# A change to a kernel

A Trainium2 kernel in raw Bass. Each change is traced through the code before it is run; then its result is given, and at the end why.

## The inputs

From the reference program:

~~~python
D_MODEL = 1024
BATCH = 1
SEQ = 512
DEPTH = 1
DEC_BATCH = 8
DEC_SEQ = 8
PAST_LEN = 4096
PAGE_SIZE = 128
PLE_DIM = 256
MIX_WIDTH = D_MODEL
MLSTM_WIDTH = MIX_WIDTH // 2
MLSTM_HEADS = 4
MLSTM_DH = MLSTM_WIDTH // MLSTM_HEADS
MLSTM_CHUNK = 64
POOL_WIDTH = MIX_WIDTH - MLSTM_WIDTH
POOL_WINDOWS = (2, 4, 8, 16)
POOL_GROUPS = len(POOL_WINDOWS)
POOL_GDIM = POOL_WIDTH // POOL_GROUPS
POOL_BUF = max(POOL_WINDOWS) - 1
IN_COLS = 4 * MLSTM_WIDTH + 2 * MLSTM_HEADS + POOL_WIDTH
N_EXPERTS = 64
TOP_K = 8
N_EXPERT_GROUPS = 8
TOPK_GROUPS = 4
EXPERT_FF = 256
SHARED_FF = 256
ROUTED_SCALE = 2.5
MOE_BLOCK = 1024
NORM_EPS = 1e-6
kernel_name = "hymba_mlstm_pool_moe_ple_step"
~~~

The reference program's inputs, by name, type and shape:

~~~text
x_prompt: float32 [1, 512, 1024]
x_sample: float32 [8, 8, 1024]
p_prompt: float32 [1, 1, 512, 256]
p_sample: float32 [1, 8, 8, 256]
state_C: float32 [1, 8, 4, 128, 128]
state_n: float32 [1, 8, 4, 128]
state_m: float32 [1, 8, 4]
state_pool: float32 [1, 8, 15, 512]
norm_mix_g: float32 [1, 1024]
w_in: float32 [1, 1024, 2568]
b_igate: float32 [1, 4]
b_fgate: float32 [1, 4]
head_norm_g: float32 [1, 512]
w_pool: float32 [1, 4, 128, 128]
pool_scale: float32 [1, 512]
w_out: float32 [1, 1024, 1024]
norm_ffn_g: float32 [1, 1024]
router_w: float32 [1, 1024, 64]
router_bias: float32 [1, 64]
ex_w1: float32 [1, 64, 1024, 256]
ex_w3: float32 [1, 64, 1024, 256]
ex_w2: float32 [1, 64, 256, 1024]
sh_w1: float32 [1, 1024, 256]
sh_w3: float32 [1, 1024, 256]
sh_w2: float32 [1, 256, 1024]
norm_ple_g: float32 [1, 1024]
w_ple_gate: float32 [1, 1024, 1024]
w_ple_proj: float32 [1, 256, 1024]
final_norm_g: float32 [1024]
~~~

## The kernel

This version passes the check below. Parts that the changes do not touch are left out, as marked.

~~~python
from contextlib import ExitStack
import concourse.bass as bass
from concourse import mybir
F32 = mybir.dt.float32
I32 = mybir.dt.int32
BF16 = mybir.dt.bfloat16
ALU = mybir.AluOpType
ACT = mybir.ActivationFunctionType
AX = mybir.AxisListType
P = 128
EPS = 1e-6
NEG = -1e30
# ... lines 13 to 15 left out
def psum_groups(NT, H, KH):
# ... lines 17 to 26 left out
        if i >= 1:
            g += [(("mix", i - 1, n), "s") for n in range(2)]
    g += [(("pp",), "s"), (("ps",), "s"), (("nat",), "v")]
    for h in range(H):
        g += [(("S", h, j), "v") for j in range(4)]
        g += [(("o", h), "s")]
        if h == 0:
            g += [(("o", NT - 1), "s")]
        g += [(("num", h, i), "s") for i in range(4)]
    g += [(("n0",), "v"), (("Ms", 0), "v"), (("Ms", 1), "v"), (("Ss",), "v")]
    def halves(key, i, e):
        return [((key, i, n), e) for n in range(1 if i == NT - 1 else 2)]
    def turned(i):
        return [(("x2T", i, 0), "v"), (("x2T", i, 1), "s")]
    def state(h):
        return [(("C", h, c), "v") for c in range(3)]
    g += [(("kn", 0), "v"), (("kn", 1), "v"), (("kns",), "s"), (("nS",), "s")]
    g += [(("Cp", 0), "s"), (("Cp", 1), "s"), (("kn", 2), "v"), (("haT", 0), "v")]
    g += [(("kn", 3), "v"), (("Cp", 2), "s"), (("wo", 0, 0), "v"), (("haT", 1), "v")]
    g += [(("wo", 0, 1), "v"), (("Cp", 3), "s"), (("haT", 2), "v")]
    g += [(("wo", 1, 0), "v")] + turned(0) + [(("haT", 3), "v"), (("wo", 1, 1), "v")] + state(0) + [(("r", 0), "s")]
    g += [(("wo", 2, 0), "v")] + turned(1) + [(("haT", 4), "v")] + state(1)
    g += [(("wo", 2, 1), "v")] + state(2) + [(("r", 1), "s")]
# ... lines 50 to 58 stand in the diff
    for a in range(4):
        g += halves("pj", tail[a], "s")
    g += [(("ysum",), "v"), (("pj", tail[4], 0), "s")] + norm3(0)
    g += [(("pj", tail[4], 1), "s"), (("gt", tail[0], 0), "s")] + norm3(1)
    for a in range(1, NT):
        g += [(("gt", tail[a], 0), "s")] + norm3(a + 1) + [(("gt", tail[a], 1), "s")]
    return g
def tail_order(NT):
    return [NT - 1] + list(range(NT - 1))
def expert_steps(kinds):
    steps, p = [], 0
    for kind in kinds:
        if kind == "S":
            steps.append(("S", (p,), 0))
            p += 1
        elif kind == "Q":
            steps.append(("Q", (p, p + 1), 0))
            p += 2
        else:
            steps += [("P", (p, p + 1), 0), ("P", (p + 2, p + 1), 1), ("P", (p + 3, p + 1), 2)]
            p += 4
    return steps
def decoder_step(nc, x_prompt, x_sample, p_prompt, p_sample, state_C, state_n, state_m, state_pool,
# ... lines 82 to 86 left out
    _, SEQ, DM = x_prompt.shape
    NB, DS, _ = x_sample.shape
    H = state_C.shape[2]
    NE = ex_w1.shape[1]
# ... lines 91 to 93 left out
    NP_ = SEQ // P
    NT = NP_ + 1
# ... lines 96 to 99 left out
    KT = DM // P
    MW = H * P
    DE = P + 1
    ROWS = [P] * NP_ + [NS]
# ... lines 104 to 110 left out
    AHEAD = 6
# ... lines 112 to 116 left out
    FIXED = 5
# ... lines 118 to 142 left out
    with ctx:
# ... lines 144 to 154 left out
        xT = sb("xT", [P, KT, T])
        mixpj = sb("mixpj", [P, NT * DM])
        mixT = mixpj[:, 0:KT * T].rearrange("p (c t) -> p c t", t=T)
        proj = mixpj[:, :].rearrange("p (i n) -> p i n", n=DM)
        ring = sb("ring", [P, 2, KT * 512])
# ... lines 160 to 163 left out
        ident = sb("ident", [P, P])
        tri = sb("tri", [P, P])
        before = sb("before", [P, P], BF16)
# ... lines 167 to 181 left out
        g3 = small[:, 12:12 + KT]
        g1 = small[:, 20:20 + KT]
        g1_row = sb("g1_row", [KT, P])
# ... lines 185 to 191 left out
        arena = sb("arena", [P, ARENA])
# ... lines 193 to 217 left out
        wg = over(pt_at, KT * 36).rearrange("p (c n) -> p c n", n=36)
# ... lines 219 to 261 left out
        WORDS = 2 * KT * FF
# ... lines 263 to 268 left out
        NC = 5 * NT
# ... lines 270 to 275 left out
        tquo = table[:, :, NT:2 * NT]
        tpick = table[:, :, 2 * NT:NC].bitcast(BF16).rearrange("p e (i c) -> p e i c", c=6)
        xg = [ex(DM) for _ in range(2)]
        lower = ex(NG * NG).rearrange("p (a b) -> p a b", b=NG)
        top = ex(NT * K).rearrange("p (i k) -> p i k", k=K)
        ids, key_col, rank_col = (ex(1)[0:NE, :] for _ in range(3))
        revs = ex(NE)[0:NE, :]
        sh_at = anat_at - 2 * KT * FF
        assert used["experts"] <= sh_at and sh_at >= nb_at + H * DE
        og = [arena[:, sh_at + DM * k:sh_at + DM * k + DM] for k in range(2)]
        sw13 = arena[:, sh_at:anat_at].rearrange("p (w c f) -> p w c f", w=2, f=FF)
        ex(anat_at - used["experts"])
        hs = ex(FF)
        hh = ex(FF)
        hu = ex(FF)
        hT = ex(2 * P).rearrange("p (c t) -> p c t", t=P)
        cols = [ex(NC) for _ in range(2)]
        match32 = [ex(NT * P // 2).bitcast(BF16).rearrange("p (i q j) -> p i q j", q=4, j=32) for _ in range(2)]
        inq = [ex(NT * 4).rearrange("p (i a) -> p i a", a=4) for _ in range(2)]
        valq = [ex(NT * 4 * 6 // 2).bitcast(BF16).rearrange("p (i a c) -> p i a c", a=4, c=6) for _ in range(2)]
        picked = ex(4 * 6).rearrange("p (a c) -> p a c", c=6)
        colsx = ex(NC)
        matchx_raw = ex(NT * P // 2)
        matchx = matchx_raw.bitcast(BF16).rearrange("p (i q j) -> p i q j", q=4, j=32)
        rank_row, keys = (ex(NE)[0:NE, :] for _ in range(2))
        hits_raw = ex(NE)
        hits = hits_raw[0:NE, :]
        inqx = hits_raw[:, 0:NT * 3].rearrange("p (i a) -> p i a", a=3)
        valqx = hits_raw[:, NT * 3:NT * 3 + NT * 3 * 6 // 2].bitcast(BF16).rearrange("p (i a c) -> p i a c", a=3, c=6)
        np_k, np_c = keys[0:1, :].bitcast(I32), rank_row[0:1, :]
        rank_i, rev_i = (matchx_raw[0:NE, NE * k:NE * k + NE].bitcast(I32) for k in range(2))
        id_i = matchx_raw[0:NE, 2 * NE:2 * NE + 1].bitcast(I32)
        selb = ex(NT * NE // 2).bitcast(BF16).rearrange("p (i e) -> p i e", e=NE)
        sc_, bi_, t1_ = (g_a[:, NT * NE * k:NT * NE * (k + 1)].rearrange("p (i e) -> p i e", e=NE) for k in range(3))
        place_i, quo_i, mod_i = (t.bitcast(I32) for t in (sc_, bi_, t1_))
        rbias = g_a[:, 3 * NT * NE:3 * NT * NE + NE]
        sw2 = arena[:, sh_at + 2 * DM:sh_at + 4 * DM].rearrange("p (c n) -> p c n", n=DM)
        ptile = [xg[1][:, PLE * i:PLE * i + PLE] for i in range(NP_)] + [xgT_raw[:, 0:PLE]]
        sel_at = DM // 2
        t2_, sel_, gt_ = (xgT_raw[:, sel_at + NT * NE * k:sel_at + NT * NE * (k + 1)].rearrange("p (i e) -> p i e", e=NE)
                          for k in range(3))
        gs_ = xgT_raw[:, sel_at + 3 * NT * NE:sel_at + 3 * NT * NE + 8 * NT * NG].rearrange(
            "p (k i g) -> p k i g", i=NT, g=NG)
        assert sel_at + 3 * NT * NE + 8 * NT * NG <= 2 * DM and KT * (T + NE) <= NT * DM
        assert xgT_at + sel_at >= v_at and xgT_at + 2 * DM <= nb_at and NP_ * PLE <= DM and PLE <= sel_at
        hTs = [mixpj[:, WORDS + 2 * P * i:WORDS + 2 * P * (i + 1)] for i in range(3)] + [
            xT_flat[:, WORDS:WORDS + 2 * P], mixpj[:, WORDS + 6 * P:WORDS + 6 * P + 2 * NS]]
        hTs = [t.rearrange("p (c t) -> p c t", c=2) for t in hTs]
        rw = mixpj[:, KT * T:KT * T + KT * NE].rearrange("p (c e) -> p c e", e=NE)
        QS = NB * (NS + DS)
        qws = [xT_flat[:, QS * h:QS * h + QS] for h in range(H)]
        qwd = xT_flat[:, 0:H * QS].rearrange("p (h b s) -> p h b s", h=H, s=NS + DS)[:, :, :, 0:DS]
        w_pj = arena[:, sh_at + 2 * DM:sh_at + 4 * DM].rearrange("p (c h n) -> p c h n", c=2, h=2)
        pTp = g_a[:, 0:2 * SEQ].rearrange("p (c t) -> p c t", t=SEQ)
        pTs = pTs_raw[:, :].rearrange("p (c t) -> p c t", t=NS)
        def pT(i):
            return pTp[:, :, P * i:P * i + P] if i < NP_ else pTs
        place32 = [c[:, 0:NT] for c in cols]
        placeq = [c[:, NT:2 * NT] for c in cols]
        pick6 = [c[:, 2 * NT:NC].bitcast(BF16).rearrange("p (i c) -> p i c", i=NT) for c in cols]
        xs2 = [over(k_at + DM * b, DM) for b in range(2)]
        gsig = xg
# ... lines 338 to 353 left out
        s_keys, s_quo, s_table = sem("s_keys"), sem("s_quo"), sem("s_table")
# ... lines 355 to 359 left out
        filled = sem("filled")
# ... lines 361 to 374 left out
        s_sh, s_sh2, s_p, s_rt = sem("s_sh"), sem("s_sh2"), sem("s_p"), sem("s_rt")
# ... lines 376 to 384 left out
        s_order, s_weigh, s_split = sem("s_order"), sem("s_weigh"), sem("s_split")
# ... lines 386 to 398 left out
        dve_step, act_step, pool_step = sem("dve_step"), sem("act_step"), sem("pool_step")
        GROUPS = psum_groups(NT, H, KT)
# ... lines 401 to 405 left out
        def free_bank(pe, *key):
            g = AT[key]
            if g >= 8:
                e, n = ORD[GROUPS[g - 8][0]]
                pe.wait_ge(drained[e], n)
            return bank[g % 8]
# ... lines 412 to 458 left out
        def _(sp):
# ... lines 460 to 500 left out
            sp.dma_start(rbias, bc(router_bias[0])).then_inc(s_rt, 16)
# ... lines 502 to 553 left out
            def load13(k, e):
                for w, src in enumerate((ex_w1, ex_w3)):
                    sp.dma_start(w13[k][:, w],
                                 src[0, bass.ds(e, 1)].rearrange("a (p c) f -> p (a c) f", c=KT)).then_inc(s_w13[k], 16)
# ... lines 558 to 560 left out
            def expert(m):
                return sp.value_load(order[0:1, bass.ds(m, 1)], min_val=0, max_val=NE - 1)
# ... lines 563 to 570 left out
            for i in range(NP_):
                sp.dma_start(ptile[i], p_prompt[0, 0, P * i:P * i + P, :]).then_inc(s_p, 16)
            sp.dma_start(ptile[NP_][0:NS, :], p_sample[0].rearrange("b t n -> (b t) n")).then_inc(s_p, 16)
# ... lines 574 to 577 left out
            for p in (1, 2, 4, 3):
                if home(p) == 3:
                    after(sp, "sh", NP_ - 1)
# ... lines 581 to 583 left out
            sp.wait_ge(s_order, 2)
            sp.wait_ge(s_np, 1)
            passes = sp.value_load(np_i[0:1, 0:1], min_val=1, max_val=PASSES)
            def half_pass(done, place, stop):
                e = {}
                for n in range(HS + 1):
                    now = [p for p in REFILL[n] if p < stop] if n < HS else []
                    then = [p for p in REFILL[n - 1] if p < stop] if n else []
                    for p in now:
                        e[p] = expert(place(p))
# ... lines 594 to 641 left out
        def _(pool):
            n_step = [0]
            def link(ins):
                n_step[0] += 1
                ins.then_inc(pool_step, 1)
                pool.wait_ge(pool_step, n_step[0])
            pool.memset(wg, 0.0).then_inc(s_const, 1)
            pool.memset(neg_half, -0.5)
            link(pool.memset(ident[:, :], 0.0))
            pool.affine_select(out=ident[:, :], in_=ident[:, :], compare_op=ALU.not_equal, fill=1.0, base=0,
# ... lines 652 to 673 left out
            for i in range(NT):
# ... lines 675 to 677 left out
                pool.tensor_scalar(diag[0:r, i, 0:r], ident[0:r, 0:r], rstd[0:r, i:i + 1], None, ALU.mult
# ... lines 679 to 779 left out
            def split(n, i0, i1, e0, e1):
                pool.wait_ge(s_weigh, n)
                gates = gt_[:, i0:i1, e0:e1]
                parts = [tpick[:, e0:e1, i0:i1, c].rearrange("p e i -> p i e") for c in range(2, 6)]
                pool.tensor_copy(parts[0], t2_[:, i0:i1, e0:e1])
                for k in range(3):
                    ins = pool.tensor_copy(parts[k + 1], gates)
                    if k < 2:
                        link(ins)
                        link(pool.tensor_tensor(gates, gates, parts[k + 1], ALU.subtract))
                ins.then_inc(s_split, 1)
            split(1, 0, 2, 0, NE)
# ... lines 792 to 797 left out
            pool.tensor_copy(tpick[:, :, :, 0], partf[:, :].unsqueeze(1).to_broadcast([P, TE, NT]))
            pool.tensor_copy(tpick[:, :, :, 1], tilef[:, :].unsqueeze(1).to_broadcast([P, TE, NT]))
            link(pool.memset(xg[0], 0.0))
            RANKS = {"S": FIXED - 1, "P": 4, "Q": NE - HP // 16 * 6}
# ... lines 802 to 806 left out
                    run = 4 if what == "P" else len(ps)
                    at = min(ps)
                    ins = pool.iota(ranks[:, :, at:at + run], pattern=[[in_half[what], 2], [1, run]],
                                    base=RANKS[what] + count[what], channel_multiplier=0)
                    count[what] += run
            assert count == in_half
            link(ins)
            pool.iota(rank_i[:, 0:FIXED], pattern=[[1, FIXED]], base=0, channel_multiplier=0)
            pool.iota(id_i, pattern=[[0, 1]], base=0, channel_multiplier=1)
            pool.iota(rev_i[:, 0:NE - FIXED], pattern=[[-1, NE - FIXED]], base=NE - 1, channel_multiplier=0)
            link(pool.iota(rev_i[:, NE - FIXED:NE], pattern=[[1, FIXED]], base=1, channel_multiplier=0))
            pool.tensor_copy(rank_row, rank_i)
            pool.tensor_copy(ids, id_i)
            link(pool.tensor_copy(revs, rev_i))
            pool.tensor_scalar(revs[:, NE - FIXED:NE], revs[:, NE - FIXED:NE], float(1 << 16), None, ALU.mult
                               ).then_inc(s_const, 1)
            def silu_product(n):
                r = ROWS[SHARED_ORDER[n]]
                pool.wait_ge(s_silu_sh, n + 1)
                if n:
                    after(pool, "shT", SHARED_ORDER[n - 1])
                pool.tensor_tensor(hh[0:r, :], hu[0:r, :], hs[0:r, :], ALU.mult).then_inc(s_hsh, 1)
            silu_product(0)
# ... lines 830 to 836 stand in the diff
                pool.sem_inc(s_carried, 1)
            def gather(at, j):
                b, k = j % 2, depth(j)
                pool.wait_ge(s_index, at)
                wait_on_its_own()
                for a in range(4):
                    pool.indirect_dma_start(xg[b][:, 256 * a:256 * a + 256], None, xs_quarter,
                                            bass.IndirectOffsetOnAxis(slot[k][:, a:a + 1], 0),
# ... lines 845 to 850 stand in the diff
            with pool.Fori(0, passes, 1) as r:
                def scatter(base, j):
                    b = (j + 1) % 2
                    pool.wait_ge(s_out0, base + j)
                    pool.wait_ge(s_out1, base + j)
                    wait_on_its_own()
                    pool.indirect_dma_start(y_dram, bass.IndirectOffsetOnAxis(outrow[b][:, 0:1], 0),
                                            og[b], None, bounds_check=K * T - 1, oob_is_err=False
                                            ).then_inc(s_scatter[b], 16)
                def step(base, j, first=False):
                    pool.wait_ge(s_xgT, base + (j + 1))
                    gather(base + (j + 3), j + 2)
                    if not first:
                        scatter(base, j)
                for j in range(STEPS):
                    step(r * STEPS, j, j == 0)
                scatter(r * STEPS, STEPS)
            pool.wait_ge(s_xgT, passes * STEPS + 2)
            wait_on_its_own()
            for a, i in enumerate(TAIL):
                half_rms(a)
                if a >= 2:
                    final_rms(a - 2)
# ... lines 874 to 881 left out
        def _(act):
# ... lines 883 to 947 left out
            def sh(n):
                i = SHARED_ORDER[n]
                r = ROWS[i]
                b = full_bank(act, "sh", i)
# ... lines 952 to 956 left out
                drain("s", ins, "sh", i)
                wait_drained(act, "sh", i)
                act.sem_inc(s_silu_sh, 1)
            def sht(i):
                r = ROWS[i]
                b = full_bank(act, "shT", i)
                drain("s", act.copy(hTs[i], b[:, 0:2 * P].rearrange("p (c t) -> p c t", t=P)[:, :, 0:r]),
                      "shT", i)
# ... lines 965 to 978 left out
            for i in range(1, NP_):
                square2(i)
                scores(i - 1)
                x2t(i)
            square2(NP_)
            b = full_bank(act, "nout")
            act.copy(nout[:, 0:P], b[0:NB * H, 0:P])
            drain("s", act.copy(nout[0:H, P:2 * P], b[0:H, P:2 * P]), "nout")
            scores(3)
            x2t(4)
            sh(0)
            scores(4)
            sh(1)
            sht(0)
            sh(2)
            sht(1)
            sh(3)
            sht(NP_)
            act.wait_ge(s_quo, 1)
            act.copy(tquo[:, 0:NE - FIXED, :].rearrange("p e i -> p i e"), quo_i[:, :, 0:NE - FIXED])
            act.copy(tmod[:, 0:NE - FIXED, :].rearrange("p e i -> p i e"), mod_i[:, :, 0:NE - FIXED]
                     ).then_inc(s_table, 1)
# ... lines 1001 to 1008 stand in the diff
            sh(4)
            sht(2)
            sht(3)
            def pj(i):
                r = ROWS[i]
                if i == NP_:
                    b = full_bank(act, "pj", i, 0)
                    act.copy(proj[0:r, i, 0:512], b[0:r, :])
                    drain("s", act.copy(proj[0:r, i, 512:DM], b[r:2 * r, :]), "pj", i, 0)
                    return
                for n in range(2):
                    pj_half(i, n)
            def pj_half(i, n):
                b = full_bank(act, "pj", i, n)
                drain("s", act.copy(proj[:, i, 512 * n:512 * n + 512], b[:, :]), "pj", i, n)
            act.wait_ge(s_np, 1)
            passes = act.value_load(np_i[0:1, 0:1], min_val=1, max_val=PASSES)
            with act.Fori(0, passes, 1) as r:
                def out(base, half, j):
                    b = (j + 1) % 2
                    act.wait_ge(s_mm2, base + j)
                    act.wait_ge(s_scatter[b], half + (j + 1) // 2 * 16)
                    act.copy(og[b][:, 0:512], bank[5][:, :]).then_inc(s_out0, 1)
                def step(base, half, j, first=False):
                    act.wait_ge(s_mm1, base + (j + 1))
                    act.activation(hs, bank[2][:, 0:FF], ACT.Silu).then_inc(s_silu, 1)
                    if not first:
# ... lines 1036 to 1050 left out
            def gates(a, n):
# ... lines 1052 to 1086 left out
            gates(0, 0)
            x3t(1)
            square3(1)
            for a in range(1, NT):
                gates(a, 0)
                if a + 1 < NT:
                    square3(a + 1)
                    x3t(a + 1)
                    gates(a, 1)
# ... lines 1096 to 1098 left out
            gates(NT - 1, 1)
            final_square_half(1, ssf)
        @block.vector
        def _(dve):
            n_step = [0]
            def link(ins):
                n_step[0] += 1
                ins.then_inc(dve_step, 1)
                dve.wait_ge(dve_step, n_step[0])
# ... lines 1108 to 1126 left out
            drain("v", dve.tensor_copy(g1, b[:, 0:KT]), "g1")
# ... lines 1128 to 1151 left out
            link(dve.scalar_tensor_tensor(out=r_l, in0=r_f, scalar=0.0, in1=r_l, op0=ALU.min, op1=ALU.subtract))
            dve.wait_ge(s_const, 3)
            link(dve.tensor_tensor_scan(r_e, keep, r_l, 0.0, ALU.mult, ALU.add))
            link(dve.tensor_tensor(a_row, r_i, r_e, ALU.subtract))
# ... lines 1156 to 1161 left out
            dve.tensor_tensor(srow[:, NS:2 * NS].rearrange("p (b t) -> p b t", t=DS), m0b,
                              M_row[:, SEQ:T].rearrange("p (b t) -> p b t", t=DS), ALU.subtract)
            dve.tensor_tensor(srow[:, 2 * NS:2 * NS + NB], m0row, M_row[:, SEQ + DS - 1:T:DS], ALU.subtract
# ... lines 1165 to 1200 left out
            def pooling(g):
# ... lines 1202 to 1207 left out
                dve.scalar_tensor_tensor(out=dst[:, 16:SEQ], in0=win[:, R + 16:SEGP], scalar=1.0 / w,
                                         in1=uext[:, g, R + 16:SEGP], op0=ALU.mult, op1=ALU.subtract)
                seg = slice(SEGP, EXT)
                dve.scalar_tensor_tensor(
# ... lines 1212 to 1214 left out
                    op0=ALU.mult, op1=ALU.subtract)
                link(dve.tensor_tensor(dst[:, 0:16], win[:, R:R + 16], rcnt[:, g, :], ALU.mult))
                dve.tensor_tensor(dst[:, 0:16], dst[:, 0:16], uext[:, g, R:R + 16], ALU.subtract
# ... lines 1218 to 1237 left out
            for h in range(H):
# ... lines 1239 to 1242 left out
                for j in range(NP_):
                    dve.tensor_scalar(D[:, BLK[j]:BLK[j + 1]], m_bc[h % 2][:, P * j:SEQ], anat[:, 0, j, h:h + 1], 0.0,
                                      ALU.subtract, ALU.max).then_inc(s_dif, 1)
# ... lines 1246 to 1331 left out
            for k in range(2):
# ... lines 1333 to 1335 left out
                dve.tensor_tensor(Ds[:, hh2, :], ms[0:NS, :, 0:NS],
                                  anat[0:NS, 0, NP_, hh2].unsqueeze(2).to_broadcast([NS, 2, NS]), ALU.subtract)
# ... lines 1338 to 1395 left out
            def part(i0, i1):
                q = Part()
                q.i0, q.i1, q.n = i0, i1, i1 - i0
                q.sc, q.bi, q.t1, q.t2, q.sel, q.gt = (t[:, i0:i1] for t in (sc_, bi_, t1_, t2_, sel_, gt_))
                q.g = [gs_[:, k, i0:i1] for k in range(8)]
                return q
            def choose_groups(q):
# ... lines 1403 to 1408 left out
                link(dve.tensor_tensor(q.bi, q.sc, rbias.unsqueeze(1).to_broadcast([P, q.n, NE]), ALU.add))
# ... lines 1410 to 1434 left out
            def choose_experts(q):
                for i in range(q.i0, q.i1):
                    dve.max(top[:, i, :], t1_[:, i, :])
                link(dve.memset(small[0:1, 30:31], 0.0))
                for i in range(q.i0, q.i1):
                    dve.match_replace(out=t2_[:, i, :], in_to_replace=top[:, i, :], in_values=t1_[:, i, :],
# ... lines 1441 to 1447 left out
            def weigh(q):
# ... lines 1449 to 1451 left out
                for i in range(q.i0, q.i1):
                    dve.tensor_tensor_scan(t2_[:, i, :], onesf[:, 0:NE], sel_[:, i, :], -1.0, ALU.mult, ALU.add)
# ... lines 1454 to 1472 left out
            def expert(m):
                return dve.value_load(order[0:1, bass.ds(m, 1)], min_val=0, max_val=NE + AHEAD - 1)
# ... lines 1475 to 1499 left out
            def one_hots(base, mixed, j, own, common):
                if joins(j):
                    w, lanes = (3, iotam[:, :]) if kind(j) == "P" else (2, iotar[:, :])
                    one_hot_common(mixed + SHARED[j + 1], common, w, lanes)
                w, lanes = {"S": (4, iotaq[:, :]), "P": (3, iotam[:, :]), "Q": (2, iotar[:, :])}[kind(j)]
                one_hot(base + (j + 1), j % 2, own, w, lanes).then_inc(s_onehot, 1)
# ... lines 1506 to 1518 left out
            def first_index(j):
                index(j + 1, j, full_bank(dve, "pk", j), turn_of(j), lambda ins: drain("v", ins, "pk", j))
            def turned_rows(at, b):
                dve.wait_ge(s_gather[b], at)
                dve.transpose(xgT[b][:, :, :].rearrange("p c (a t) -> p a c t", t=32),
                              xg[b].rearrange("p (a c t) -> p a c t", c=KT, t=32)).then_inc(s_xgT, 1)
            heads = [NE - 1 - k for k in range(FIXED)]
            def table_of(es):
                link(dve.tensor_single_scalar(quo_i[:, :, es], place_i[:, :, es], 5, ALU.arith_shift_right))
                link(dve.tensor_copy(tquo[:, es, :].rearrange("p e i -> p i e"), quo_i[:, :, es]))
                link(dve.tensor_single_scalar(quo_i[:, :, es], place_i[:, :, es], 31, ALU.bitwise_and))
                link(dve.tensor_copy(tmod[:, es, :].rearrange("p e i -> p i e"), quo_i[:, :, es]))
            fixed, others = slice(NE - FIXED, NE), slice(0, NE - FIXED)
            b = full_bank(dve, "pos")
            pos = b[:, 0:NT * NE].rearrange("p (i e) -> p i e", e=NE)
            link(dve.scalar_tensor_tensor(out=t1_, in0=pos, scalar=1.0, in1=sel_, op0=ALU.add, op1=ALU.mult))
            link(dve.tensor_scalar(place_i[:, :, fixed], t1_[:, :, fixed], -1.0, None, ALU.add))
            table_of(fixed)
            dve.wait_ge(s_split, 2)
            one_hots(0, 0, 0, heads[0], None)
            dve.wait_ge(s_const, 5)
            count = b[0:NE, NT * NE:(NT + 1) * NE]
            dve.scalar_tensor_tensor(out=keys, in0=count, scalar=float(NE), in1=revs, op0=ALU.mult, op1=ALU.add
# ... lines 1542 to 1568 stand in the diff
            link(dve.tensor_reduce(np_f[0:1, 3:4], np_c[:, :], AX.X, ALU.max))
            link(dve.tensor_tensor(np_f[0:1, 0:1], np_f[0:1, 0:1], np_f[0:1, 3:4], ALU.max))
            link(dve.tensor_scalar(np_f[0:1, 1:2], np_f[0:1, 0:1], -0.5, 1.0 / P, ALU.add, ALU.mult))
            link(dve.tensor_scalar(np_c[:, 0:PASSES - 1], iotaf[0:1, 1:PASSES], np_f[0:1, 1:2], None, ALU.is_lt))
# ... lines 1573 to 1585 stand in the diff
                dve.tensor_copy(table[:, NE + k:NE + k + 1, 0:NT], row[:, :, 0:NT])
                dve.tensor_scalar(table[:, NE + k:NE + k + 1, NT:2 * NT], row[:, :, NT:2 * NT],
                                  (-4.0, -3.0, -3.0, -3.0, -3.0, -3.0)[k], None, ALU.add)
                dve.tensor_copy(table[:, NE + k:NE + k + 1, 2 * NT:NC], row[:, :, 2 * NT:NC])
            dve.wait_ge(s_np, 1)
            passes = dve.value_load(np_i[0:1, 0:1], min_val=1, max_val=PASSES)
            with dve.Fori(0, passes, 1) as r:
                def out(base, half, j):
                    b = (j + 1) % 2
                    dve.wait_ge(s_mm2, base + j)
                    dve.wait_ge(s_scatter[b], half + (j + 1) // 2 * 16)
                    dve.tensor_copy(outrow[b][:, :], yrow[depth(j - 1)][:, :])
                    dve.tensor_copy(og[b][:, 512:DM], bank[6][:, :]).then_inc(s_out1, 1)
                def add_second(ys, n):
                    dve.wait_ge(s_yf, ys + (n + 1))
                    b = bank[Y_BANKS[n % 3]]
                    if n == 0:
                        parts = [(x[0:NS, NP_, 0:512], b[0:NS, :]), (x[0:NS, NP_, 512:DM], b[NS:2 * NS, :])]
                    else:
                        c = 512 * ((n - 1) % 2)
                        parts = [(x[:, (n - 1) // 2, c:c + 512], b[:, :])]
                    for into, y in parts:
                        ins = dve.scalar_tensor_tensor(out=into, in0=y, scalar=in_first[0:y.shape[0], :], in1=into,
                                                       op0=ALU.mult, op1=ALU.add)
                    ins.then_inc(s_yd, 1)
                def step(base, half, rows, mixed, ys, j, first=False):
# ... lines 1612 to 1614 left out
                    if not first:
# ... lines 1616 to 1622 left out
                    one_hots(base, mixed, j + 4, expert(own), expert(common) if joins(j + 4) else None)
# ... lines 1624 to 1711 left out
        def _(pe):
            def turn(key, i, src):
                r = ROWS[i]
                for n in range(2):
                    b = free_bank(pe, key, i, n)
                    for c in range(4):
                        s = (4 * n + c) * P
                        ins = pe.transpose(b[:, P * c:P * c + r], src[0:r, s:s + P], ident[0:r, 0:r])
# ... lines 1720 to 1733 left out
            b = free_bank(pe, "g1")
            pe.transpose(b[:, 0:KT], g1_row[:, :], ident[0:KT, 0:KT]).then_inc(filled, 1)
# ... lines 1736 to 1738 left out
            def spread_rstd(n, tiles):
                b = free_bank(pe, "rB", n)
# ... lines 1741 to 1749 left out
            b = free_bank(pe, "g")
            for c in range(KT):
                for n in range(2):
                    ins = pe.matmul(b[NS * n:NS * n + 36, 0:TH], wg[:, c, :], xT[:, c, TH * n:TH * n + TH],
                                    start=(c == 0), stop=(c == KT - 1))
            ins.then_inc(filled, 1)
            spread_rstd(1, (NP_,))
            for name in ("q", "k", "u"):
                chunk_in(pe, name)
                w = chunk(name).rearrange("p (c n) -> p c n", n=512)
                for j in range(H):
                    for n in range(2):
                        b = free_bank(pe, name, j, n)
                        reduce_over(b[:, 0:TH], lambda c: w[:, c, P * j:P * j + P],
                                    lambda c: xT[:, c, TH * n:TH * n + TH], KT).then_inc(filled, 1)
            pe.wait_ge(s_state, 32)
            b = free_bank(pe, "buf")
            for j in range(H):
                ins = pe.transpose(b[:, P * j:P * j + NB * R], bufnat[:, P * j:P * j + P], ident[0:NB * R, 0:NB * R])
            ins.then_inc(filled, 1)
            def natural(key, i):
                b = free_bank(pe, key, i)
                w = chunk(key).rearrange("p (c n) -> p c n", n=512)
                if i == NP_:
                    two_lanes(b, sample, lambda c: w[:, c, 0:256], lambda c: w[:, c, 256:512], 256, KT
                              ).then_inc(filled, 1)
                    return
                reduce_over(b[0:ROWS[i], :], lambda c: xT[:, c, tok(i)], lambda c: w[:, c, :], KT
                            ).then_inc(filled, 1)
            chunk_in(pe, "v")
            for i in range(NT):
# ... lines 1781 to 1785 left out
                for n in range(2):
                    b = free_bank(pe, "mix", j, n)
                    pe.matmul(b[:, 0:TH], wp[:, j, :], pooled[:, j % 2, TH * n:TH * n + TH], start=True, stop=True
                              ).then_inc(filled, 1)
            b = free_bank(pe, "pp")
            for j in range(H):
                ins = pe.transpose(b[0:R, P * j:P * j + P], uext[:, j, SEQ:SEGP], ident[:, :])
            ins.then_inc(filled, 1)
            b = free_bank(pe, "ps")
            for j in range(H):
                ins = pe.transpose(b[0:NS, P * j:P * j + P],
                                   us[:, j, :], ident[:, :])
            ins.then_inc(filled, 1)
            pe.wait_ge(s_em, 1)
            b = free_bank(pe, "nat")
            for a, row in enumerate((a_row, em_row)):
                for i in range(NT):
                    n0 = (a * NT + i) * H
                    ins = pe.transpose(b[0:ROWS[i], n0:n0 + H], row[:, tok(i)], ident[0:H, 0:H])
# ... lines 1805 to 1807 left out
            for h in range(H):
                for j in range(NP_):
                    b = free_bank(pe, "S", h, j)
# ... lines 1811 to 1816 left out
                for i in range(NP_):
                    b = free_bank(pe, "num", h, i)
# ... lines 1819 to 1823 left out
            b = free_bank(pe, "n0")
            pe.transpose(b[:, 0:NB * H], n0nat, ident[0:NB * H, 0:NB * H]).then_inc(filled, 1)
            W = 2 * NS + NB
            for k in range(2):
                b = free_bank(pe, "Ms", k)
# ... lines 1829 to 1831 left out
            b = free_bank(pe, "Ss")
# ... lines 1833 to 1835 left out
            def turn_k(h):
                b = free_bank(pe, "kn", h)
                for j in range(NP_):
                    ins = pe.transpose(b[:, P * j:P * j + P], kT[:, h, P * j:P * j + P], ident[:, :])
                ins.then_inc(filled, 1)
            def prompt_state(h):
                wait_drained(pe, "kn", h)
                b = free_bank(pe, "Cp", h)
                reduce_over(b[:, 0:DE], lambda c: kw[:, h % 2, c, :], lambda c: v[:, c, h, :], NP_).then_inc(filled, 1)
            def turn_ha(i):
                pe.wait_ge(s_ha, i + 1)
                b = free_bank(pe, "haT", i)
                r = ROWS[i]
                for h in range(H):
                    ins = pe.transpose(b[:, P * h:P * h + r], ha[0:r, i % 2, P * h:P * h + P], ident[0:r, 0:r])
                ins.then_inc(filled, 1)
            def sample_state(h):
                pe.wait_ge(s_vb, h + 1)
                for c in range(3):
                    nb_ = min(3, NB - 3 * c)
                    b = free_bank(pe, "C", h, c)
                    pe.matmul(b[:, 0:nb_ * DE], kws[:, h, :], Vb[0:NS, 3 * c:3 * c + nb_, :], start=True, stop=True
                              ).then_inc(filled, 1)
            def wo(i, n):
                if i == NP_:
                    b = free_bank(pe, "wo", i, 0)
                    w = [chunk(f"wo{n}").rearrange("p (c n) -> p c n", n=512) for n in range(2)]
                    two_lanes(b, lambda c: mixT[:, c, tok(i)], lambda c: w[0][:, c, :], lambda c: w[1][:, c, :],
                              512, KT).then_inc(filled, 1)
# ... lines 1865 to 1867 left out
                b = free_bank(pe, "wo", i, n)
                w = chunk(f"wo{n}").rearrange("p (c n) -> p c n", n=512)
                reduce_over(b[0:ROWS[i], :], lambda c: mixT[:, c, tok(i)], lambda c: w[:, c, :], KT
# ... lines 1871 to 1874 left out
            def router(i):
# ... lines 1876 to 1878 left out
                b = free_bank(pe, "r", i)
                reduce_over(b[0:r, 0:NE], lambda c: xT[:, c, tok(i)], lambda c: rw[:, c, :], KT).then_inc(filled, 1)
            def first(i, c0=0, c1=KT):
                r = ROWS[i]
                b = free_bank(pe, "sh", i)
                if i == NP_:
                    two_lanes(b, sample, lambda c: sw13[:, 0, c, :], lambda c: sw13[:, 1, c, :], FF, KT
                              ).then_inc(filled, 1)
                    return
                for c in range(c0, c1):
                    ins = pe.matmul(b[0:r, :], xT[:, c, tok(i)], sw13[:, :, c, :], start=(c == 0), stop=(c == KT - 1))
                if c1 == KT:
                    ins.then_inc(filled, 1)
            def turn_h(i):
                r = ROWS[i]
                pe.wait_ge(s_hsh, SHARED_ORDER.index(i) + 1)
                b = free_bank(pe, "shT", i)
                for c in range(2):
                    ins = pe.transpose(b[:, P * c:P * c + r], hh[0:r, P * c:P * c + P], ident[0:r, 0:r])
# ... lines 1898 to 1900 left out
            b = free_bank(pe, "kns")
            for h in range(H):
                ins = pe.transpose(b[0:NS, P * h:P * h + P], kT[:, h, SEQ:T], ident[:, :])
            ins.then_inc(filled, 1)
            wait_drained(pe, "Ms", 1)
            b = free_bank(pe, "nS")
# ... lines 1907 to 1959 left out
            b = free_bank(pe, "nout")
            pe.transpose(b[0:NB * H, 0:P], C0[:, :, :, P].rearrange("p b h -> p (b h)"), ident[:, :])
            pe.transpose(b[0:H, P:2 * P], Cp[:, :, P], ident[:, :]).then_inc(filled, 1)
            pe.wait_ge(s_sh, 16 * 8)
            first(0, 0, 3)
            router(3)
            first(0, 3, 5)
            turn_x(4)
            first(0, 5, KT)
            router(4)
            first(1)
            turn_h(0)
            first(NP_)
            def positions():
                pe.wait_ge(s_sel0, 2)
                b = free_bank(pe, "pos")
                for i in range(NT + 1):
                    for k in range(min(i + 1, NT)):
                        ins = pe.matmul(b[:, NE * i:NE * i + NE], before[:, :] if k == i else onesb[:, :],
                                        selb[:, k, :], start=(k == 0), stop=(k == min(i, NT - 1)))
                ins.then_inc(filled, 1)
            def pick(at, b, out, j, common):
                t, w = turn_of(j), LANES[kind(j)]
                pe.wait_ge(s_onehot, at)
                for i in range(NT):
                    ins = pe.matmul(out[:, 6 * t:6 * t + 6 * w], match32[b][:, i].rearrange("p q j -> p (q j)"),
                                    valq[b][:, i, 0:w].rearrange("p a c -> p (a c)"), start=(i == 0),
                                    stop=(i == NT - 1))
                if common:
                    wx = 3 if kind(j) == "P" else 2
                    for i in range(NT):
                        ins = pe.matmul(out[:, 6 * (w + t):6 * (w + wx)], matchx[:, i].rearrange("p q j -> p (q j)"),
                                        valqx[:, i, t:wx].rearrange("p a c -> p (a c)"), start=(i == 0),
                                        stop=(i == NT - 1))
                return ins
            def first_pick(j):
                b = free_bank(pe, "pk", j)
                pick(j + 1, j % 2, b, j, j > 0).then_inc(filled, 1)
            positions()
            turn_h(1)
            first(2, 0, 7)
# ... lines 2001 to 2020 stand in the diff
            pe.wait_ge(s_np, 1)
            passes = pe.value_load(np_i[0:1, 0:1], min_val=1, max_val=PASSES)
            for key, _ in GROUPS[AT["shT", 3] - 7:AT["shT", 3] + 1]:
                wait_drained(pe, *key)
            with pe.Fori(0, passes, 1) as r:
                def lanes(j):
                    n = P * LANES[kind(j)] // 4
                    return (slice(0, n), slice(n, P)) if shares(j) else (slice(0, P),)
                def in_lanes(b, j, lhs, rhs, start, stop):
                    if kind(j) != "P":
                        for t, p in zip(lanes(j), places(j)):
                            ins = pe.matmul(b[t, :], lhs[:, t], rhs(home(p)), start=start, stop=stop)
                        return ins
                    own, common = places(j)
                    for lane in range(4):
                        t = slice(LANE * lane, LANE * lane + LANE)
                        ins = pe.matmul(b[t, :], lhs[:, t], rhs(home(own if lane < 3 else common)), start=start,
                                        stop=stop)
                    return ins
                def mm2(base, r, j):
                    pe.wait_ge(s_hT, base + (j + 1))
                    for p in places(j):
                        pe.wait_ge(s_w2[home(p)], r * (LOADS[home(p)] * 32) + (loads_before(p) * 16 + 16))
# ... lines 2044 to 2061 left out
                def step(base, r, j):
# ... lines 2063 to 2068 left out
                    for c in range(KT):
                        wc = 2 * (c % 4) + c // 4
                        ins = in_lanes(bank[2], j, xgT[b][:, c], lambda k: w13[k][:, :, wc, :], c == 0, c == KT - 1)
# ... lines 2072 to 2077 left out
                    for c in range(2):
                        ins = pe.transpose(bank[4][:, P * c:P * c + P], hh[:, c:FF:2], ident[:, :])
# ... lines 2080 to 2084 left out
            def pj(i):
                r = ROWS[i]
                w = w_pj
                if i == NP_:
                    b = free_bank(pe, "pj", i, 0)
                    two_lanes(b, lambda c: pT(i)[:, c], lambda c: w[:, c, 0], lambda c: w[:, c, 1], 512, 2
# ... lines 2091 to 2094 left out
            def pj_half(i, n):
                b = free_bank(pe, "pj", i, n)
                leave_loop(AT["pj", i, n] % 8)
                reduce_over(b[:, :], lambda c: pT(i)[:, c], lambda c: w_pj[:, c, n], 2).then_inc(filled, 1)
# ... lines 2099 to 2105 left out
            def ysum():
                y = y8[0]
                b = free_bank(pe, "ysum")
# ... lines 2109 to 2114 left out
            def gate_part(i, n, c0, c1):
                r = ROWS[i]
                w = chunk(f"gt{n}").rearrange("p (c n) -> p c n", n=512)
                for c in range(c0, c1):
                    ins = pe.matmul(bank[AT["gt", i, n] % 8][0:r, :], xT[:, c, tok(i)], w[:, c, :], start=(c == 0),
                                    stop=(c == KT - 1))
                return ins
            def norm3(a):
# ... lines 2123 to 2127 left out
                for n in range(2):
                    b = free_bank(pe, "x3T", i, n)
                    for c in range(4):
                        s = (4 * n + c) * P
                        ins = pe.transpose(b[:, P * c:P * c + r], x[0:r, i, s:s + P], ident[0:r, 0:r])
# ... lines 2133 to 2135 left out
            wait_drained(pe, "pT", NT - 1)
# ... lines 2137 to 2145 left out
            b = free_bank(pe, "gt", NP_, 0)
            w = [chunk(f"gt{n}").rearrange("p (c n) -> p c n", n=512) for n in range(2)]
            two_lanes(b, sample, lambda c: w[0][:, c, :], lambda c: w[1][:, c, :], 512, KT).then_inc(filled, 1)
            norm3(1)
            for a in range(1, NT):
                i = TAIL[a]
                free_bank(pe, "gt", i, 0)
                wait_drained(pe, "x3T", i, 0)
                gate_part(i, 0, 0, KT // 2)
                wait_drained(pe, "x3T", i, 1)
                gate_part(i, 0, KT // 2, KT).then_inc(filled, 1)
                free_bank(pe, "gt", i, 1)
                gate_part(i, 1, 0, KT // 2)
                norm3(a + 1)
                gate_part(i, 1, KT // 2, KT).then_inc(filled, 1)
# ... lines 2161 to 2166 left out
def kernel(**inputs):
# ... lines 2168 to 2178 left out
    heads, dh = inputs["state_n"].shape[2:]
# ... lines 2180 to 2182 left out
    for b in (batch, nb):
        shapes += [(depth, b, heads, dh, dh), (depth, b, heads, dh), (depth, b, heads), (depth, b, rows, width)]
# ... lines 2185 to 2189 left out
~~~

## The check

Each version is built for the chip and then run in the instruction-level simulator with its race detector on. The run must end, and the outputs must be finite and agree with the reference within bounds. A version can fail by a data race, a semaphore race, a deadlock, NaN or inf, wrong values, a read of memory that it has not written, or a refusal by the build. The simulator fills memory that was never written with NaN and refuses most reads of bytes that still belong to an earlier tile.

## Change 1, to the kernel above

~~~diff
--- before.py
+++ after.py
@@ -50,9 +50,9 @@
     g += [(("wo", 3, 0), "v")] + turned(2) + state(3) + [(("wo", 3, 1), "v"), (("r", 2), "s")]
     g += [(("wo", 4, 0), "v")] + turned(3) + [(("nout",), "s"), (("r", 3), "s")] + turned(4)
     g += [(("sh", 0), "s"), (("r", 4), "s"), (("sh", 1), "s"), (("shT", 0), "s"), (("sh", 4), "s"), (("pos",), "v")]
-    g += [(("shT", 1), "s"), (("pk", 0), "v"), (("sh", 2), "s"), (("shT", 4), "s"), (("ord",), "v")]
+    g += [(("shT", 1), "s"), (("pk", 0), "v"), (("sh", 2), "s"), (("shT", 4), "s")]
     g += [(("pT", i), "s") for i in range(NT)]
-    g += [(("pk", 1), "v"), (("sh", 3), "s"), (("shT", 2), "s"), (("pk", 2), "v"), (("shT", 3), "s")]
+    g += [(("pk", 1), "v"), (("ord",), "v"), (("sh", 3), "s"), (("shT", 2), "s"), (("pk", 2), "v"), (("shT", 3), "s")]
     def norm3(a):
         return [(("x3T", tail[a], 0), "v"), (("x3T", tail[a], 1), "s")] if a < NT else []
     tail = tail_order(NT)
@@ -830,7 +830,12 @@
             silu_product(1)
             silu_product(2)
             split(2, 2, NT, NE - FIXED, NE)
-            split(2, 2, NT, 0, NE - FIXED)
+            gates = gt_[:, 2:NT, 0:NE - FIXED]
+            parts = [tpick[:, 0:NE - FIXED, 2:NT, c].rearrange("p e i -> p i e") for c in range(2, 6)]
+            pool.tensor_copy(parts[0], t2_[:, 2:NT, 0:NE - FIXED])
+            link(pool.tensor_copy(parts[1], gates))
+            link(pool.tensor_tensor(gates, gates, parts[1], ALU.subtract))
+            link(pool.tensor_copy(parts[2], gates))
             for k in range(2):
                 pool.wait_ge(s_xsd[k], 16 * (3 - k))
             def wait_on_its_own():
@@ -845,6 +850,8 @@
                                             bounds_check=4 * T - 1, oob_is_err=False).then_inc(s_gather[b], 16)
             gather(1, 0)
             silu_product(3)
+            link(pool.tensor_tensor(gates, gates, parts[2], ALU.subtract))
+            pool.tensor_copy(parts[3], gates).then_inc(s_split, 1)
             gather(2, 1)
             pool.wait_ge(s_np, 1)
             passes = pool.value_load(np_i[0:1, 0:1], min_val=1, max_val=PASSES)
@@ -1001,8 +1008,6 @@
             act.wait_ge(s_table, 1)
             for i in range(NT):
                 b = full_bank(act, "pT", i)
-                if i == 0:
-                    act.wait_ge(s_order, 2)
                 r = ROWS[i]
                 drain("s", act.copy(pT(i), b[:, 0:2 * P].rearrange("p (c t) -> p c t", t=P)[:, :, 0:r]),
                       "pT", i)
@@ -1542,27 +1547,23 @@
                                      ).then_inc(s_keys, 1)
             drain("v", dve.tensor_reduce(np_f[0:1, 0:1], b[0:1, NT * NE:(NT + 1) * NE], AX.X, ALU.max), "pos")
             first_index(0)
+            one_hots(0, 0, 1, heads[1], heads[2])
+            first_index(1)
+            link(dve.tensor_scalar(place_i[:, :, others], t1_[:, :, others], -1.0, None, ALU.add))
+            link(dve.tensor_single_scalar(quo_i[:, :, others], place_i[:, :, others], 5, ALU.arith_shift_right))
+            dve.tensor_single_scalar(mod_i[:, :, others], place_i[:, :, others], 31, ALU.bitwise_and
+                                     ).then_inc(s_quo, 1)
             dve.wait_ge(s_keys, 1)
             link(dve.tensor_tensor(hits, keys, ident[0:NE, 0:NE], ALU.mult))
             link(dve.tensor_reduce(key_col, hits, AX.X, ALU.add))
             link(dve.tensor_scalar(hits, keys, key_col, None, ALU.is_gt))
             link(dve.tensor_reduce(rank_col, hits, AX.X, ALU.add))
             dve.tensor_scalar(hits, rank_row, rank_col, None, ALU.is_equal).then_inc(s_order, 1)
-            link(dve.tensor_scalar(place_i[:, :, others], t1_[:, :, others], -1.0, None, ALU.add))
-            link(dve.tensor_single_scalar(quo_i[:, :, others], place_i[:, :, others], 5, ALU.arith_shift_right))
-            dve.tensor_single_scalar(mod_i[:, :, others], place_i[:, :, others], 31, ALU.bitwise_and
-                                     ).then_inc(s_quo, 1)
+            one_hots(0, 0, 2, heads[3], None)
             b = full_bank(dve, "ord")
             dve.tensor_scalar(order[0:1, 0:NE], b[0:1, 0:NE], 0.25, None, ALU.add).then_inc(s_order, 1)
             drain("v", dve.tensor_scalar(np_k[:, :], b[0:1, NE:2 * NE], 0.25, None, ALU.add), "ord")
-            one_hots(0, 0, 1, heads[1], heads[2])
             wait_drained(dve, "ord")
-            dve.wait_ge(s_order, 2)
-            heads += [expert(k) for k in range(FIXED, AHEAD - 1)]
-            first_index(1)
-            dve.wait_ge(s_table, 1)
-            dve.wait_ge(s_split, 3)
-            one_hots(0, 0, 2, heads[3], None)
             link(dve.tensor_scalar(np_k[:, :], np_k[:, :], 6, 1023, ALU.arith_shift_right, ALU.bitwise_and))
             link(dve.tensor_copy(np_c[:, :], np_k[:, :]))
             link(dve.tensor_tensor(np_c[:, :], np_c[:, :], np_w[:, :], ALU.mult))
@@ -1573,13 +1574,16 @@
             link(dve.tensor_reduce(np_f[0:1, 2:3], np_c[:, 0:PASSES - 1], AX.X, ALU.add))
             dve.tensor_copy(np_i[0:1, 1:2], np_f[0:1, 2:3])
             dve.tensor_scalar(np_i[0:1, 0:1], np_f[0:1, 2:3], 1.0, None, ALU.add).then_inc(s_np, 1)
+            first_index(2)
             dve.wait_ge(s_silu_sh, NT)
             after(dve, "shT", 2)
             dve.tensor_tensor(hh, hu, hs, ALU.mult).then_inc(s_hsh, 1)
             turned_rows(64, 0)
-            first_index(2)
             one_hots(0, 0, 3, heads[4], None)
             turned_rows(64, 1)
+            dve.wait_ge(s_order, 2)
+            dve.wait_ge(s_table, 1)
+            dve.wait_ge(s_split, 3)
             heads += [expert(AHEAD - 1)]
             for k in range(AHEAD):
                 row = table[:, bass.ds(heads[k], 1), :]
@@ -2001,20 +2005,20 @@
             first_pick(0)
             first(2, 7, KT)
             turn_h(NP_)
+            pe.wait_ge(s_p, 16 * NT)
+            for i in range(NT):
+                r = ROWS[i]
+                b = free_bank(pe, "pT", i)
+                for c in range(2):
+                    ins = pe.transpose(b[:, P * c:P * c + r], ptile[i][0:r, P * c:P * c + P], ident[0:r, 0:r])
+                ins.then_inc(filled, 1)
+            first_pick(1)
+            first(3, 0, 6)
             pe.wait_ge(s_order, 1)
             b = free_bank(pe, "ord")
             pe.matmul(b[0:1, 0:NE], ids, hits, start=True, stop=True)
             pe.matmul(b[0:1, NE:2 * NE], key_col, hits, start=True, stop=True).then_inc(filled, 1)
-            pe.wait_ge(s_p, 16 * NT)
-            for i in range(NT):
-                r = ROWS[i]
-                b = free_bank(pe, "pT", i)
-                for c in range(2):
-                    ins = pe.transpose(b[:, P * c:P * c + r], ptile[i][0:r, P * c:P * c + P], ident[0:r, 0:r])
-                ins.then_inc(filled, 1)
-            first(3, 0, 4)
-            first_pick(1)
-            first(3, 4, KT)
+            first(3, 6, KT)
             turn_h(2)
             first_pick(2)
             turn_h(3)
~~~

### Trace

1. The hunks, in order:
- `psum_groups`: `ord` moves from before the `pT` groups to after `pk 1`.
- Pool: the third `split` is unrolled. Its last subtract and copy, which raise `s_split` to 3, move after `gather(1, 0)` and `silu_product(3)`.
- ACT: `act.wait_ge(s_order, 2)` before the `pT` copies goes away.
- DVE: `one_hots` for step 1, `first_index(1)` and the place/quo/mod block move before the `hits` block. `one_hots` for step 2 moves before `ord`. `first_index(2)` moves up. The waits for `s_order` 2, `s_table` 1 and `s_split` 3 move after `turned_rows(64, 1)`.
- PE: the `pT` transposes, `first_pick(1)` and six chunks of `first(3)` come before the `ord` matmuls.

2. PSUM order. Count from `sh 0`=0: r4=1, sh1=2, shT0=3, sh4=4, pos=5, shT1=6, pk0=7, sh2=8, shT4=9, pT0..pT4=10..14, pk1=15, ord=16, sh3=17, shT2=18, pk2=19, shT3=20. PE fills pT0..4, pk1, ord, sh3 (its increment comes at `c1 == KT`, after ord), shT2, pk2, shT3. This matches the list. DVE drains pk0, pk1, ord, pk2 in list order, and ACT drains pT, sh3, shT2, shT3. The counts hold.

3. Is there a cycle? ACT's `pT` copies wait for `s_quo`, which now follows `first_index(1)`, which needs pk1 filled. PE must first pass the pT banks: pT4 (14) needs group 6, shT1, and pk1 (15) needs group 7, pk0. Group 17 needs group 9, shT4. ACT drains shT1 and shT4 before its `s_quo` wait. shT2 (18) needs pT0, which ACT drains once `s_quo` is up. `turn_h(2)` needs `s_hsh` from `silu_product(3)`, which stands after `gather(1, 0)` and needs only `s_index` 1. No cycle appears.

4. Does dropping the ACT wait expose `g_a`? `pTp` is `g_a[:, 0:1024]`. It covers `place_i` 0..320, `quo_i` 320..640, `mod_i` (which is `t1_`) 640..960 and `rbias` 960..1024. DVE's last touches of these are the linked place and quo operations and the mod operation carrying `s_quo`. ACT's reads of quo and mod end in `s_table`, for which ACT waits. The later DVE lines printed read no `g_a`. This closes on `s_quo` and `s_table`.

5. Do the early `one_hots` need `s_table` or `s_split` 3? `heads[1]`..`heads[4]` are NE-2..NE-5. Those columns come from `table_of(fixed)`, the first two splits and Pool's copies of `partf` and `tilef`, and `dve.wait_ge(s_split, 2)` already stands. The waits for other experts still precede `expert(AHEAD - 1)`. The removed `heads +=` covered `range(5, 5)`, which is empty. Closed.

6. The split `gates` lie at `xgT_raw` columns 512+640=1152 to 1472. If the two `xgT` halves are 1024 columns each (the line is left out), that is within `xgT[1]`. `turned_rows(64, 1)` writes it and now precedes the `s_split` 3 wait. The link is Pool's final copy, then `gather(2, 1)` issued, then `s_gather[1]`. Between copy and gather stand only the `s_index` wait and `pool.sem_inc(s_carried, 1)`. The Trainium skill (GPSIMD Engine Reference) says consecutive Pool instructions are no barrier between cores, so this order rests on queue order and a DMA's duration. It is a possible race, not a certain one.

7. `ptile` fills `xg[1]`, with the last tile in `xgT_raw[:, 0:256]`. `gather(2, 1)` waits for `s_index` 2, which follows pk1 filled, and PE transposes all five tiles before pk1. The same chain covers `turned_rows(64, 0)`. Closed.

8. Does moving `hits` later clobber anything? `hits_raw = ex(NE)` holds `hits` (partitions 0..63, 64 fp32 columns). It also holds `inqx` at columns 0..15 and `valqx` at 15..60 (NT*3=15, plus 15*6/2=45). `matchx` lies in its own region. So `hits` and `valqx` are the same bytes.

9. Who writes and reads `valqx`? `one_hots(0, 0, 1, heads[1], heads[2])` passes a common expert. Steps 2 and 3 pass `None` as common, so `joins` must be false there and they belong to the same "P" triple: steps ("P", 1, 2), ("P", 3, 2), ("P", 4, 2), with expert place 2 common to turns 0, 1, 2. `first_pick(2)` calls `pick(3, 0, b, 2, True)`. With t=1 and wx=3 it reads `matchx` and `valqx[:, i, 1:3]`. Its wait is `s_onehot` ≥ 3.

10. The new DVE sequence:
- step-1 one-hots write `valqx`;
- `first_index(1)` waits for pk1;
- `hits` is written four times, ending with 0/1 from `rank_row` equal to `rank_col`;
- `one_hots(0, 0, 2, heads[3], None)` writes no common values;
- PE runs `first_pick(2)`.

The previous order finished `hits` and its `ord` read before the step-1 one-hots, so `valqx` survived to turn 2. Now partitions 0..63 hold the `hits` pattern there.

11. Is that a race? The first pick is ordered before `hits` by pk1 and the third after it by `s_onehot`. The `ord` matmul is ordered by `s_order` 1. Every access is ordered, so the damage is to data, on every schedule.

12. The size of the damage. Each of the 64 rows of `hits` holds mostly 0.0 and a single 1.0 (bf16 0x3F80 in the upper half), so the bytes are finite. The common expert's values for ranks 32..63 (turn 1) and 64..95 (turn 2) vanish for tokens in partitions 0..63, replaced by zeros and stray ones. The average load is 576*8/64 = 72 tokens, so these ranks are occupied.

13. The consequence. The picked values feed `slot` and `outrow`, and the indirect scatter writes `y_dram` rows with `bounds_check=K * T - 1`. A lost entry sends its row to a wrong index or out of range. The true `y_dram` row, one of the eight for a token, is then never written. No printed line zeroes `y_dram`; the DRAM setup lines are left out. Unwritten memory is NaN, so the read of that row would meet NaN. If the scratch is initialised somewhere unseen, the same tokens come out finite but wrong.

14. Weighing. The `hits` over `valqx` overwrite is certain and comes ahead of any possible ordering complaint about `gates`. It should show as NaN through unwritten `y_dram` rows, with plain wrong values as the nearest alternative and the step 6 race behind it. The forecast is a failure.

Verdict before the run: it produces NaN or inf (chance of passing: 4 in 100).

### Result

The version failed with a data race.

~~~text
RaceCondition: Single-core race (core 0)
WRITE(arena) without proper synchronization with prior op READ(arena) which is Pool instruction #190, but this WRITE is only synchronized with Pool instructions through #189.
Prior Instruction I-1967 :  PL TensorCopy wait:S[pool_step]>=65 out=[dt.bfloat16@arena_set+29255:[[50900, 128], [6, 3], [50, 59]]] in=[dt.float32@arena_set+13568:[[25450, 128], [64, 3], [1, 59]]]  update:S[s_split]++1
Current Instruction I-4730 : DVE StreamTranspose wait:S[s_gather1]>=64 out=[dt.float32@arena_set+13312:[[25450, 128], [32, 4], [128, 8], [1, 32]]] in=[dt.float32@arena_set+17408:[[25450, 128], [1, 1024]]]  update:S[s_xgT]++1
~~~

## Trying a fix

Step 6: I-1967, Pool #190, reads `gates` from 13568, inside I-4730's 1024 columns from 13312; `s_gather1` covers only through #189. `s_split` 3 must precede `turned_rows(64, 1)`. Steps 8 to 10 stand too: `hits` overwrites live `valqx`; `revs`, dead once `s_keys` is up, can hold it.

~~~diff
--- before.py
+++ after.py
@@ -300,5 +300,5 @@
         rank_row, keys = (ex(NE)[0:NE, :] for _ in range(2))
         hits_raw = ex(NE)
-        hits = hits_raw[0:NE, :]
+        hits = revs
         inqx = hits_raw[:, 0:NT * 3].rearrange("p (i a) -> p i a", a=3)
         valqx = hits_raw[:, NT * 3:NT * 3 + NT * 3 * 6 // 2].bitcast(BF16).rearrange("p (i a c) -> p i a c", a=3, c=6)
@@ -1581,8 +1581,8 @@
             turned_rows(64, 0)
             one_hots(0, 0, 3, heads[4], None)
+            dve.wait_ge(s_split, 3)
             turned_rows(64, 1)
             dve.wait_ge(s_order, 2)
             dve.wait_ge(s_table, 1)
-            dve.wait_ge(s_split, 3)
             heads += [expert(AHEAD - 1)]
             for k in range(AHEAD):
~~~

The Pool increment needs nothing that follows `turned_rows(64, 1)`, so the earlier wait adds no cycle. `hits` now starts after the key operation has finished reading `revs`, and `valqx` keeps its values for turns 1 and 2. No space or PSUM count changes. The remaining risks are a left-out later use of `revs` and the earlier `first_index(2)`, whose slot depth is not printed. A pass is more likely than not. Chance of passing: 77 in 100.

The patched version passed the check.

The pass confirms that the race is gone and that no later fault trips the check; the patched version was not run on a chip. It cures the fault: `s_split` 3 counts the copy whose input the transpose overwrites. It gives up the overlap of that transpose with Pool's final copy. The move of `hits` to `revs` was not tested alone, and calling `revs` dead presumes that no left-out line reads it later.

## Why change 1 failed

The rule comes from the message and from the Trainium skill's GPSIMD page: completion gates only what waits on the instruction's semaphore, not the next Pool instruction. `wait_on_its_own` contains only `pool.sem_inc(s_carried, 1)`, so Pool issues the gathers without waiting for the copy. Before the change the wait stood before `one_hots(0, 0, 2, ...)`, ahead of both transposes.

On a chip four gathers must land between a small copy and the write; whether it would ever go wrong is not run.

The trace in hindsight. Step 6 reached the right pair but closed it as "a possible race, not a certain one", because the order "rests on queue order and a DMA's duration". Duration orders nothing for the detector, so the missing wait is reported whatever the timing. Step 14 then ranked it behind the overwrite.

Step 6 also took all of `gt_` (1152 to 1472) for `gates`. `gates` starts at tile 2, so it spans 1280 to 1466 of `xgT_raw`; the overlap stands. Step 10 miscounts: three operations write `hits` (the product, `is_gt` and `is_equal`), not four, since the two reductions write `key_col` and `rank_col`. Step 3 leaves out that `silu_product(3)` also waits for `s_silu_sh` 4 and for `shT` 4. ACT supplies the first before its `s_quo` wait, and PE fills `shT` 4 before the `pT` transposes, so the finding of no cycle stands.

The overwrite of `valqx` in steps 8 to 12 follows from the printed layout, the printed order and the reads in `pick`, though `one_hot_common`, which should write `valqx`, is left out. It is absent from the patched version, where `hits` lies in `revs`. Its outcome was not run. Step 13's NaN assumed that nothing initialises `y_dram`; finite wrong values were open too, as that step says. Either would have shown only after the transpose at which the run stopped.

To carry over. When a wait on a Pool instruction's semaphore moves down, check every read and write it used to precede against the reads and writes of that instruction and of those the wait covered before it. To the detector, a DMA issued later from Pool and its completion semaphore do not prove that an earlier Pool compute instruction has finished, unless Pool passed a wait that covers that instruction (its own increment or that of a later Pool compute instruction, for example), or executed an explicit drain, before it issued the DMA.
